# A change to a kernel

A Trainium2 kernel in raw Bass. Each change is traced through the code before it is run; then its result is given, and at the end why.

## The inputs

From the reference program:

~~~python
D_MODEL = 1024
BATCH = 1
SEQ = 512
DEPTH = 2
GRID_W = 64
CHUNK = 128
Q_BLOCK = 128
D_A = D_MODEL // 2
H_A = 8
HD_A = D_A // H_A
D_B = D_MODEL // 2
HEAD_DIM = 64
H_B = D_B // HEAD_DIM
KV_HEADS = 2
Q_PER_KV = H_B // KV_HEADS
D_KV = KV_HEADS * HEAD_DIM
ROPE_AXIS_DIM = HEAD_DIM // 2
ROPE_THETA = 10000.0
EPS = 1e-6
SPLITS = (D_A, D_A, D_A, D_B, D_KV, D_KV, D_B)
D_IN = sum(SPLITS)
D_MIX = D_A + D_B
DEPTH_2 = 1
N_META = 16
BLOCK = 128
PAD = BLOCK - N_META
SB_HEADS = 8
SB_WIDTH = SB_HEADS * HEAD_DIM
SWA_Q_HEADS = 16
SWA_KV_HEADS = 2
SWA_GROUP = SWA_Q_HEADS // SWA_KV_HEADS
SWA_WIDTH = SWA_Q_HEADS * HEAD_DIM
SWA_KV_WIDTH = SWA_KV_HEADS * HEAD_DIM
WINDOW = 128
RMS_EPS = 1e-6
SPLITS_2 = (SB_WIDTH, SB_WIDTH, SB_WIDTH, SWA_WIDTH, SWA_KV_WIDTH, SWA_KV_WIDTH, SB_WIDTH, SWA_WIDTH, D_MODEL, D_MODEL)
IN_COLS = sum(SPLITS_2)
_drawn_inputs = setup_inputs
def setup_inputs(seed=0):
    out = dict(first_inputs(seed))
    for name, value in second_inputs(seed + 1).items():
        if name != "x":
            out[name + "_2"] = value
    return out
def setup_inputs(seed=0):
    import zlib
    import numpy as np
    out = dict(_drawn_inputs(seed))
    spreads = {}
    factors = {'ln_a_b': 3.499,
     'q_norm_g': 8.0,
     'k_norm_g': 8.0,
     'meta_tokens_2': 4.277,
     'norm_gain_2': 8.0,
     'attn_sinks_2': 8.0,
     'final_norm_gain_2': 2.711}
    for name, (base, spread) in spreads.items():
        noise = np.random.default_rng([zlib.crc32(name.encode()), seed]).standard_normal(out[name].shape)
        drawn = base * np.exp(spread * noise) if base else spread * noise
        out[name] = __import__('jax').numpy.asarray(drawn.astype(out[name].dtype))
    for name, factor in factors.items():
        out[name] = (out[name] * factor).astype(out[name].dtype)
    return out
~~~

## The kernel

This version passes the check below. Parts that the changes do not touch are left out, as marked.

~~~python
import numpy as np
import concourse.bass as bass
from concourse import mybir
from contextlib import ExitStack
F32 = mybir.dt.float32
F32R = mybir.dt.float32r
ALU = mybir.AluOpType
ACT = mybir.ActivationFunctionType
AX = mybir.AxisListType
I32 = mybir.dt.int32
P = 128
SEQ, D = 512, 1024
NT, KT = SEQ // P, D // P
HD = 64
# ... lines 15 to 68 left out
Z_AT = [0, 512, 1024, 896]
# ... lines 70 to 73 left out
def insert_dim(ap, pos, n, step=0):
    dims = [list(d) for d in ap.ap]
    dims.insert(pos, [step, n])
    return bass.AP(ap.tensor, ap.offset, dims)
def rows_to_all(dram, offset, n):
    return bass.AP(dram.tensor, offset, [[0, P], [1, n]])
def build(nc, a, out):
    with ExitStack() as ctx:
# ... lines 82 to 163 left out
        small2 = sb("small2", [P, 256], F32, r_gain)
# ... lines 165 to 202 left out
        pw = sb("pw", [P, 4, 2, 130])
# ... lines 204 to 219 left out
        def four_heads(tile, w):
            return tile[:, 2 * (w % 2):2 * (w % 2) + 2, :, :].rearrange("p i e k -> p (i e) k")
# ... lines 222 to 357 left out
        vw_hi, vw_lo, vw_clear = sem("vw_hi"), sem("vw_lo"), sem("vw_clear")
# ... lines 359 to 362 left out
        tw_done = sem("tw_done")
        tw_hi, tw_lo = sem("tw_hi"), sem("tw_lo")
# ... lines 365 to 368 left out
        inv_ready = sem("inv_ready")
        sw_exp = sem("sw_exp")
        pw_ready = sem("pw_ready")
# ... lines 372 to 381 left out
        def _(sp):
            sp.dma_start(x[:, 0, 0:512], a["x"][0, 0:P, 0:512]).then_inc(x_loaded[0], 16)
            sp.dma_start(ident[:], a["ident"]).then_inc(const_loaded, 16)
            with sp.Fori(0, DEPTH) as l:
# ... lines 386 to 390 left out
                def w_in_slab(i):
                    col, w = IN_SLABS[i]
                    if i in HALF_K:
                        at_ = (col // 512 * 512 + (col // 256 % 2) * (4 * P * DIN1)) - D * DIN1
                        return bass.AP(a["w_in"].tensor, next_w_in + at_, [[DIN1, P], [P * DIN1, 4], [1, 512]])
                    return bass.AP(a["w_in"].tensor, next_w_in + (col - D * DIN1), [[DIN1, P], [P * DIN1, KT], [1, w]])
                def w_out_slab(i):
                    at_ = 512 * (i // 2) + (i % 2) * (4 * P * D) - D * D
                    return bass.AP(a["w_out"].tensor, next_w_out + at_, [[D, P], [P * D, 4], [1, 512]])
                def slab(i):
# ... lines 401 to 406 left out
                    if i == 0:
                        for piece, loaded in enumerate((first_loaded, w_loaded[0])):
                            at_ = bass.AP(src.tensor, src.offset + 2 * piece * P * DIN1,
                                          [[DIN1, P], [P * DIN1, 2], [1, 512]])
                            sp.dma_start(wide(raw[0])[:, 2 * piece:2 * piece + 2, :], at_).then_inc(loaded, 16)
# ... lines 412 to 440 left out
            def slab2(j):
# ... lines 442 to 444 left out
                if j in HALF_K2:
                    at_, k0 = col // 512 * 512, 4 * (col // 256 % 2)
                    src, dst = src[:, k0:k0 + 4, at_:at_ + 512], wide(raw[j % RING])
# ... lines 448 to 480 left out
        def _(pool):
# ... lines 482 to 499 left out
            with pool.Fori(0, DEPTH) as l:
# ... lines 501 to 511 left out
                for t in range(NT):
                    v = vn_buffer(t)
                    pool.wait_ge(vn_scaled, l * 4 + t + 1)
                    pool.tensor_tensor(v, v, row_gain[:, 0:512], ALU.mult).then_inc(pch, 1)
                    pool.wait_ge(pch, l * 4 + t + 1)
                    pool.tensor_tensor(v, v, row_gain[:, 512:1024], ALU.add).then_inc(vn_biased, 1)
                for c in range(4):
                    zr = zs[64:128, c, :].rearrange("p (k n) -> p k n", k=4)
                    pool.wait_ge(z_copied, l * 8 + 2 * c + 2)
                    pool.tensor_tensor(zr, zr, insert_dim(sbias[64:128, c, :], 1, 4), ALU.add).then_inc(z_biased, 1)
                pool.wait_ge(out_summed, l * 8 + 4)
                pool.tensor_tensor(half_mean[:], ssp[:, 0:8:2], eps_tile[:, 0:4], ALU.add).then_inc(pool_step, 1)
                pool.wait_ge(pool_step, l * 15 + 4 + 7)
                out_root(l, 0, 8)
                out_root(l, 1, 9)
                x_root(l, 1, 0, 10)
                x_root(l, 1, 1, 11)
                out_root(l, 2, 12)
                out_root(l, 3, 13)
                x_root(l, 1, 2, 14)
                x_root(l, 1, 3, 15)
            def split2_lo(j):
                s, n = j % RING, SLABS2[j][2]
                pool.wait_ge(whi_done, DEPTH * SLABS + j + 1)
                pool.tensor_tensor(wlo[s][:, 0:n, :], raw[s][:, 0:n, :], whi[s][:, 0:n, :].bitcast(F32),
                                   ALU.subtract).then_inc(slab_split, 1)
            pool.wait_ge(meta_sq, 1)
            m = small2[0:META, 0:1]
            pool.tensor_tensor(m, m, eps_tile[0:META, 0:1], ALU.add).then_inc(meta_step, 1)
            pool.wait_ge(meta_step, 1)
            pool.tensor_tensor(small2[0:META, 1:2], m, minus_half[0:META, 0:1], ALU.pow).then_inc(meta_root, 1)
            pool.wait_ge(slab_split, DEPTH * SLABS + 2 * RING)
            def split2_hi(j, h):
                s, n = j % RING, SLABS2[j][2]
                pool.wait_ge(sp_lo, 2 * h + 4)
                pool.wait_ge(whi_done, DEPTH * SLABS + j)
                pool.wait_ge(w_loaded[s], 16 * (DEPTH * SLABS // RING + j // RING + 1))
                pool.wait_ge(unit_done, DEPTH * UNITS + CREDIT + UNITS_BY_SLAB2[j - 2])
                pool.tensor_copy(whi[s][:, 0:n, :], raw[s][:, 0:n, :]).then_inc(whi_done, 1)
            split2_lo(2)
            pool.memset(kmp[:].bitcast(F32), 0.0).then_inc(km_clear, 1)
            for j in range(3, 6):
                split2_lo(j)
            split2_hi(6, -1)
            split2_hi(7, 2)
            split2_hi(8, 3)
            split2_hi(9, 5)
            pool.wait_ge(sp_lo, 16)
            pool.wait_ge(slab_split, DEPTH * SLABS + RING + 9)
            split2_lo(9)
            pool.wait_ge(sbo_done, 8)
            pool.memset(v_meta[0:96, :], 0.0).then_inc(vw_clear, 1)
            for j in range(10, 18):
                if j in (13, 14):
                    continue
                if j == 15:
                    pool.wait_ge(slab_split, DEPTH * SLABS + RING + j)
                split2_lo(j)
                if j == 12:
                    pool.wait_ge(tokw_copied, 3)
                    pool.wait_ge(vw_clear, 1)
                    pool.tensor_tensor(v_step[:, 1:, :], tokw[:, 1:, 1152:1280], tokw[:, 0:3, 1152:1280], ALU.subtract)\
                        .then_inc(v_step_ready, 1)
                    pool.tensor_tensor(v_step[:, 0, :], tokw[:, 0, 1152:1280], v_meta[:], ALU.subtract)\
                        .then_inc(v_step_ready, 1)
            def values_low(lo, v, hi, copy_):
                return pool.tensor_tensor(lo[:, :, :, copy_, :], v.rearrange("p t (g d) -> p t g d", g=2),
                                          hi[:, :, :, copy_, :].bitcast(F32), ALU.subtract)
            pool.wait_ge(vw_hi, 1)
            for copy_ in range(2):
                values_low(step_lo, v_step[:], step_hi, copy_).then_inc(vw_lo, 1)
            pool.wait_ge(vw_hi, 2)
            pool.wait_ge(tw_done, 10)
            for copy_ in range(2):
                values_low(before_lo[:, 0:1], insert_dim(v_meta[:], 1, 1), before_hi[:, 0:1], copy_)
                values_low(before_lo[:, 1:], tokw[:, 0:3, 1152:1280], before_hi[:, 1:], copy_).then_inc(vw_lo, 1)
            def window_out_lo(w):
                n, u = turn_of(w)
                q = slice(n * P, n * P + P)
                pool.wait_ge(yw_hi, w + 1)
                pool.tensor_tensor(qw[:, 4 * u + 1:4 * u + 4:2, q], yw[:, w % 2], qw[:, 4 * u:4 * u + 4:2, q].bitcast(F32),
                                   ALU.subtract).then_inc(ysw_ready, 1)
            def part_low(j, n, parts, hi_part):
                s, k = j % RING, slice(2 * n, 2 * n + 2)
                pool.wait_ge(hi_part, n + 1)
                ins = pool.tensor_tensor(wlo[s][:, k, :], raw[s][:, k, :], whi[s][:, k, :].bitcast(F32), ALU.subtract)
                if n == parts - 1:
                    ins.then_inc(slab_split, 1)
            def window_own_low(w):
# ... lines 601 to 620 stand in the diff
                    part_low(20, BRANCH_LOW.index(w + 1), 2, branch_hi)
            window_out_lo(15)
            for j in range(22, len(SLABS2)):
                if j in DVE_SLABS or j == 36:
                    continue
                if j - 1 in DVE_SLABS:
                    pool.wait_ge(slab_split, DEPTH * SLABS + RING + j)
                split2_lo(j)
            for t in range(NT):
                if t == 3:
                    pool.wait_ge(fin_sq, 4)
                    first = small2[:, 16:17]
                    pool.tensor_tensor(first, first, eps_tile[:, 0:1], ALU.add).then_inc(last_sum, 1)
                    pool.wait_ge(last_sum, 1)
                pool.wait_ge(fin_sq, t + 1 + t // 3)
                m = small2[:, 8 + t:9 + t]
                pool.tensor_tensor(m, m, small2[:, 16:17] if t == 3 else eps_tile[:, 0:1], ALU.add)\
                    .then_inc(pool_step, 1)
                pool.wait_ge(pool_step, 4 + 15 * DEPTH + t + 1)
                pool.tensor_tensor(small2[:, 12 + t:13 + t], m, minus_half[:, 0:1], ALU.pow).then_inc(fin_root, 1)
        N_DCH = a["N_DCH"]
        @block.scalar
        def _(act):
            act.dma_start(x[:, 0, 512:], a["x"][0, 0:P, 512:]).then_inc(x_loaded[0], 16)
            act.dma_start(norm_gain[:], rows_to_all(a["norm_gains"], 0, D)).then_inc(norm_loaded, 16)
            def split_hi(l, i):
                n = i % SLABS
                w = IN_SLABS[n][1] if n < len(IN_SLABS) else 256
                s = i % RING
                act.wait_ge(w_loaded[s], l * (8 * SLABS) + 16 * (i // RING) + 16)
                before = UNITS_BY_SLAB[n - RING] + UNITS * (i // SLABS - (n < RING))
                act.wait_ge(unit_done, l * UNITS + before + CREDIT)
                if n == len(IN_SLABS):
                    act.activation(whi[s][:, 0:4, :], raw[s][:, 0:4, :], ACT.Copy).then_inc(mix_slab_hi, 1)
                    act.activation(whi[s][:, 4:8, :], raw[s][:, 4:8, :], ACT.Copy).then_inc(whi_done, 1)
                    return
                act.activation(whi[s][:, :, 0:w], raw[s][:, :, 0:w], ACT.Copy).then_inc(whi_done, 1)
            def first_slab_hi(l, i, piece):
                if piece == 0:
                    act.wait_ge(first_loaded, l * 16 + 16 * (i // SLABS) + 16)
                    act.wait_ge(unit_done, l * UNITS + UNITS_BY_SLAB[SLABS - RING] + UNITS * (i // SLABS - 1) + CREDIT)
                else:
                    act.wait_ge(w_loaded[0], l * (8 * SLABS) + 16 * (i // RING) + 16)
                k = slice(4 * piece, 4 * piece + 4)
                act.activation(whi[0][:, k, :], raw[0][:, k, :], ACT.Copy).then_inc(whi_done if piece else first_hi, 1)
            def transposed_x(l, ahead, t):
                for half in range(2):
                    act.wait_ge(tr_done, l * 45 + ahead * 45 + 2 * t + half + 1)
                    act.activation(hhi[:, 4 * half:4 * half + 4, t * P:t * P + P],
                                   ps[:, 2 * t + half, :].rearrange("p (k n) -> p k n", k=4), ACT.Copy)\
                       .then_inc(h_hi, 1)
            ROOT = D ** -0.5
            def sum_x(l, ahead, t):
                act.activation(junk[:], x[:, t, :], ACT.Square, scale=ROOT, accum_out=ss[:, t:t + 1])\
                    .then_inc(x_summed, 1)
                act.wait_ge(x_summed, l * 4 + ahead * 4 + t + 1)
            def load_x(t):
                act.dma_start(x[:, t, :], a["x"][0, t * P:t * P + P, :]).then_inc(x_loaded[t], 16)
            load_x(1)
            act.wait_ge(x_loaded[0], 32)
            sum_x(0, 0, 0)
            act.wait_ge(x_loaded[1], 16)
            sum_x(0, 0, 1)
            load_x(2)
            first_slab_hi(0, 0, 0)
            load_x(3)
            transposed_x(0, 0, 0)
            first_slab_hi(0, 0, 1)
            act.dma_start(rope[:], a["rope1"].rearrange("c (t p) d -> p c t d", p=P)).then_inc(rope_loaded, 16)
            transposed_x(0, 0, 1)
            split_hi(0, 1)
            for t in (2, 3):
                act.wait_ge(x_loaded[t], 16)
                sum_x(0, 0, t)
            transposed_x(0, 0, 2)
            for l in range(DEPTH):
                transposed_x(l, 0, 3)
                def q_copy(t):
                    act.wait_ge(unit_done, l * UNITS + CREDIT + TILE_UNITS[t])
                    act.activation(tok[:, t, 0:512], ps[:, t, :], ACT.Copy)
# ... lines 701 to 861 left out
            def copy(o, i, scale=1.0):
                return act.activation(o, i, ACT.Copy, scale=scale)
            act.wait_ge(meta_loaded, 16)
            act.activation(junk[0:META, :], meta_row[:], ACT.Square, scale=ROOT, accum_out=small2[0:META, 0:1])\
# ... lines 866 to 870 left out
            for t in range(NT):
                unit(TILE_UNITS[t] + (t >= 2))
                copy(stacked_values(t, 0), by_pairs(ps[:, t, :])).then_inc(sv_hi, 1)
# ... lines 874 to 881 left out
            def qk_parts(i):
# ... lines 883 to 886 left out
                for e in range(2):
                    r = slice(64 * e, 64 * e + 64)
                    if i % 2 == 0:
                        for half in range(2):
                            last = copy(qsb[64 * half:64 * half + 64, 2 * (c % 2) + e, 0, :], ps[r, f, :], HD ** -0.5)
                    else:
                        last = copy(ksb[r, 2 * (c % 2) + e, :], ps[r, f, :])
                    last.then_inc(qk_hi, 1)
            def meta_keys_hi(n):
                act.wait_ge(kt_done, n + 1)
                act.wait_ge(km_clear, 1)
                for e in range(2):
                    r = slice(64 * e, 64 * e + 64)
                    last = copy(own_columns(kmp[r, 4 * n + e:4 * n + 4:2, :], n), meta_key_columns(n)[r])
                last.then_inc(km_hi, 1)
# ... lines 902 to 916 left out
            def terms_hi(h):
                if h:
                    act.wait_ge(terms_read, h)
                for n in range(2):
                    act.wait_ge(sp_done, 2 * h + n + 1)
                    copy(piece_of(spr[:, 0, :], n), piece_of(sp_[:, h % 2, :], n)).then_inc(sp_hi, 1)
            def copy_low_part(h):
                d, other = (slice(64 * e, 64 * e + 64) for e in (h % 2, 1 - h % 2))
                act.wait_ge(sbo_done, h + 1)
                copy(ymain[d, h // 2, :], ps[other, stick_bank(h, 2), :]).then_inc(sbo_copied, 1)
# ... lines 927 to 930 left out
            gate_terms(1)
            for h in range(8):
                if 1 <= h < 7:
                    stick_terms(h + 1, 1)
                for n in range(2):
                    act.wait_ge(z_summed, 2 * h + n + 1)
                    act.wait_ge(sp_lo, 2 * h + n + 1)
                    act.activation(piece_of(sp_[:, h % 2, :], n), piece_of(scores(h), n), ACT.Exp).then_inc(w_exp, 1)
                if h == 0:
                    stick_terms(1, 1)
                if h < 7:
                    stick_terms(h + 1, 0)
                    if h == 1:
                        meta_keys_hi(1)
                    terms_hi(h + 1)
                    if h < 4:
                        qk_parts(QK_LATER[h])
                    if h in (4, 5):
                        gate_terms(h - 2)
                    copy_low_part(h)
            zm = ps[:, META_BANK, :]
            act.wait_ge(z_made, 8)
            copy(zraw[:], zm).then_inc(zraw_copied, 1)
            link(act.activation(spm[:], zm, ACT.Abs))
            link(act.activation(spm[:], spm[:], ACT.Exp, scale=-1.0))
            act.activation(spm[:], spm[:], ACT.Ln, bias=1.0).then_inc(ln_meta, 1)
            act.wait_ge(sp_meta, 1)
            copy(sprm[:, 0, :], spm[:]).then_inc(sprm_hi, 1)
            act.wait_ge(sbo_done, 8)
            unit(28)
            for i in (1, 0):
                copy(tokw[:, 2 * i:2 * i + 2, 1024:1280],
                     ps[:, 1 - i, :].rearrange("p (t n) -> p t n", t=2)).then_inc(tokw_copied, 1)
            copy_low_part(7)
            unit(29)
            copy(tokm[:, 0, 0:P], ps[0:META, 2, 0:P])
            copy(v_meta[96:P, :], ps[32:64, 2, P:2 * P]).then_inc(tokm_copied, 1)
            act.wait_ge(meta_z, 1)
            act.activation(spm[:], spm[:], ACT.Exp).then_inc(meta_exp, 1)
            act.wait_ge(whi_done, DEPTH * SLABS + 10)
            split2(10)
            def values_high(hi, v):
                for copy_ in range(2):
                    last = copy(hi[:, :, :, copy_, :], v.rearrange("p t (g d) -> p t g d", g=2))
                return last
            for half in range(2):
                split2(11 + 2 * half)
                if half == 1:
                    act.wait_ge(v_step_ready, 2)
                    values_high(step_hi, v_step[:]).then_inc(vw_hi, 1)
                for t in range(NT):
                    unit(29 + 8 * half + 4 + t + 1)
                    copy(tokw[:, t, 512 * half:512 * half + 512], ps[:, t, :]).then_inc(tokw_copied, 1)
                split2(12 + 2 * half)
            def tokens_transposed_hi(p):
                i = (p + 8) % 10
                act.wait_ge(tw_done, p + 1)
                b = ps[:, 4 + p % 2, :]
                if i < 8:
                    copy(qw[0:64, 2 * i, :], b[0:64], HD ** -0.5)
                    copy(qw[64:128, 2 * i + 1, :], b[64:128], HD ** -0.5).then_inc(tw_hi, 1)
                else:
                    cols = slice(META, META + SEQ) if i == 8 else slice(0, META)
                    for g in range(2):
                        for half in range(2):
                            last = copy(kw[64 * half:64 * half + 64, 0, g, cols],
                                        b[64 * g:64 * g + 64, 0:SEQ if i == 8 else META])
                    last.then_inc(tw_hi, 1)
            for c in range(8):
                unit(45 + c + 1)
                if c >= 2:
                    act.wait_ge(gate_done, 4 + c - 1)
                act.activation(tgz(c), ps[:, 6 + c % 2, :], ACT.Tanh, scale=0.5).then_inc(z_tanh, 1)
                for p in TURNS_AT[c]:
                    tokens_transposed_hi(p)
                if c % 2 == 1 and c < 7:
                    split2(15 + c // 2)
            act.wait_ge(rope2_done, 5)
            act.wait_ge(vw_lo, 2)
            values_high(before_hi[:, 0:1], insert_dim(v_meta[:], 1, 1))
# ... lines 1011 to 1016 stand in the diff
            def window_exp(w):
                act.wait_ge(bias_ready, w + 1)
                if w >= 2:
                    act.wait_ge(tw_done, 10 + (w - 2) + 1)
                for c in range(4):
                    m = 4 * (w % 2) + c
                    last = act.activation(four_heads(pw, w)[:, c, 0:P + 1], four_scores(w)[:, c, 0:P + 1], ACT.Exp,
# ... lines 1024 to 1031 stand in the diff
                o = gate_tile(i % 2 + 2 * (i // 4), i // 2 % 2)
                act.activation(o, ps[:, 7, :], ACT.Tanh, scale=0.5).then_inc(g_tanh, 1)
            def part_hi(j, n, parts, hi_part):
                s, k = j % RING, slice(2 * n, 2 * n + 2)
                if n == 0:
                    act.wait_ge(w_loaded[s], 16 * (DEPTH * SLABS // RING + j // RING + 1))
                    act.wait_ge(unit_done, base + UNITS_BY_SLAB2[j - 2])
                ins = act.activation(whi[s][:, k, :], raw[s][:, k, :], ACT.Copy)
                ins.then_inc(hi_part, 1)
                if n == parts - 1:
                    act.wait_ge(hi_part, parts)
                    act.sem_inc(whi_done, 1)
            def window_out_hi(w):
                n, u = turn_of(w)
                act.wait_ge(swo_read, w + 1)
                copy(qw[:, 4 * u:4 * u + 4:2, n * P:n * P + P], yw[:, w % 2]).then_inc(yw_hi, 1)
            merge_tanh(0)
            for w in range(16):
                transposed_hi(w)
                if w == 14:
                    split2(21)
                if w < 14:
                    window_exp(w + 2)
                if w + 1 in GATE_SLAB_HI:
                    part_hi(19, GATE_SLAB_HI.index(w + 1), 4, gate_slab_hi)
                if w + 1 in BRANCH_HI:
# ... lines 1058 to 1063 stand in the diff
            split2(22)
            split2(23)
            for g in range(1, 4):
                j = 17 + 4 * g
                for k in range(2) if g > 1 else (1,):
                    for c in (2 * g, 2 * g + 1):
                        unit(53 + 8 * g + 2 * k + c % 2 + 1)
                        act.wait_ge(merged, c - 1)
                        act.activation(gate_tile(c, k), ps[:, 4 + 2 * k + c % 2, :], ACT.Tanh, scale=0.5)\
                            .then_inc(g_tanh, 1)
                    split2(j + 2 + k)
                split2(j + 4)
                split2(j + 5)
            split2(35)
            split2(36)
            for t in range(3):
                act.wait_ge(sum_ready, t + 1)
                act.activation(junk2, x[:, t, :], ACT.Square, scale=ROOT, accum_out=small2[:, 8 + t:9 + t])\
                    .then_inc(fin_sq, 1)
                act.wait_ge(fin_sq, t + 1)
            for half, at_ in ((0, 16), (1, 11)):
                act.wait_ge(sum_ready, 4 + half)
                act.activation(junk2[:, 0:512], x[:, 3, 512 * half:512 * half + 512], ACT.Square, scale=ROOT,
                               accum_out=small2[:, at_:at_ + 1]).then_inc(fin_sq, 1)
                act.wait_ge(fin_sq, 4 + half)
            act.wait_ge(last_gained, 2)
            act.wait_ge(fin_root, 4)
            act.activation(x[:, 3, 512:], tg[:, 2, :], ACT.Copy, scale=small2[:, 15:16]).then_inc(last_ready, 1)
            act.wait_ge(last_ready, 1)
            act.dma_start(out[0, 3 * P:, 512:], x[:, 3, 512:]).then_inc(out_done, 16)
        @block.vector
        def _(dve):
            def parts(link, hi, lo, src):
                link(dve.tensor_copy(hi, src))
                return dve.tensor_tensor(lo, src, hi.bitcast(F32), ALU.subtract)
            def normalise(l, ahead, t):
                dve.wait_ge(norm_loaded, l * 16 + ahead * 16 + 16)
                dve.wait_ge(norm_root, l * 4 + ahead * 4 + t + 1)
                dve.scalar_tensor_tensor(xs[:, t, :], x[:, t, :], norm_rs[:, t:t + 1], norm_gain[:], ALU.mult,
                                         ALU.mult).then_inc(xs_ready, 1)
            def first_slab_low(l, i, piece):
                if piece == 0:
                    dve.wait_ge(first_hi, l + i // SLABS + 1)
                else:
                    dve.wait_ge(whi_done, l * SLABS + i + 1)
                    dve.wait_ge(slab_split, l * SLABS + RING + i)
                k = slice(4 * piece, 4 * piece + 4)
                dve.tensor_tensor(wlo[0][:, k, :], raw[0][:, k, :], whi[0][:, k, :].bitcast(F32),
                                  ALU.subtract).then_inc(slab_split if piece else first_low, 1)
            def transposed_x(l, ahead, t, halves=(0, 1)):
                for half in halves:
                    dve.wait_ge(h_hi, l * 8 + ahead * 8 + 2 * t + half + 1)
                    k, n = slice(4 * half, 4 * half + 4), slice(t * P, t * P + P)
                    dve.tensor_tensor(hlo[:, k, n], ps[:, 2 * t + half, :].rearrange("p (k n) -> p k n", k=4),
                                      hhi[:, k, n].bitcast(F32), ALU.subtract).then_inc(h_ready, 1)
            def slab_low(l, i):
                s = i % RING
                w = IN_SLABS[i % SLABS][1] if i % SLABS < len(IN_SLABS) else 256
                dve.wait_ge(whi_done, l * SLABS + i + 1)
                dve.wait_ge(slab_split, l * SLABS + RING + i)
                dve.tensor_tensor(wlo[s][:, :, 0:w], raw[s][:, :, 0:w], whi[s][:, :, 0:w].bitcast(F32),
                                  ALU.subtract).then_inc(slab_split, 1)
            FIRST = 0
            dve.sem_inc(x_back, 4)
            normalise(0, 0, 0)
            normalise(0, 0, 1)
            first_slab_low(0, 0, 0)
            transposed_x(0, 0, 0, (0,))
            first_slab_low(0, 0, 1)
            transposed_x(0, 0, 0, (1,))
            transposed_x(0, 0, 1)
            slab_low(0, 1)
            normalise(0, 0, 2)
            normalise(0, 0, 3)
            transposed_x(0, 0, 2)
            for l in range(DEPTH):
                transposed_x(l, 0, 3)
                count = [FIRST]
                def link(ins):
                    count[0] += 1
# ... lines 1144 to 1150 left out
                link(dve.tensor_scalar(qk_gain[:, 0, :], qk_gain[:, 0, :], HD ** -0.5, None, ALU.mult))
                for i in range(2):
                    gain = insert_dim(qk_gain[:, i, :], 1, NT)
                    dve.tensor_tensor(rope_g[:, i, 0], rope[:, 0], gain, ALU.mult)
                    for half in range(2):
                        o, sn = by_half(rope_g[:, i, 1])[:, :, :, half, :], by_half(rope[:, 1])[:, :, :, half, :]
                        last = dve.tensor_tensor(o, sn, by_half(gain)[:, :, :, 1 - half, :], ALU.mult)
                link(last)
                heads = lambda ap: ap.rearrange("p (h d) -> p h d", d=HD)
                def turned(i):
# ... lines 1161 to 1163 left out
                    if i < 4:
                        v = heads(tok[:, i, 0:512])
                        cos = insert_dim(rope_g[:, 0, 0, i, :], 1, 8)
                        v1, v2 = heads(t1[:]), heads(t2[:])
                        for half in range(2):
                            swapped = lambda ap, a: ap.rearrange("p h (x a f) -> p (h x) a f", x=2, a=2)[:, :, a, :]
                            sn = rope_g[:, 0, 1, i, :].rearrange("p (x a f) -> p x a f", x=2, a=2)[:, :, half, :]
                            dve.tensor_tensor(swapped(v2, half).rearrange("p (h x) f -> p h x f", x=2),
                                              swapped(v, 1 - half).rearrange("p (h x) f -> p h x f", x=2),
                                              insert_dim(sn, 1, 8), ALU.mult)
                        link(dve.tensor_tensor(v1, v, cos, ALU.mult))
                    else:
                        v = tok[:, :, 512:640].rearrange("p t (h d) -> p t h d", h=2)
                        v1, v2 = (ap[:].rearrange("p (t h d) -> p t h d", t=4, h=2) for ap in (t1, t2))
                        for h in range(2):
                            for half in range(2):
                                part = lambda ap, a: by_half(ap[:, :, h, :])[:, :, :, a, :]
                                dve.tensor_tensor(part(v2, half), part(v, 1 - half),
                                                  by_half(rope_g[:, 1, 1])[:, :, :, half, :], ALU.mult)
                        link(dve.tensor_tensor(v1, v, insert_dim(rope_g[:, 1, 0], 2, 2), ALU.mult))
# ... lines 1184 to 1186 left out
                    r = insert_dim(r, 2, HD) if i < 4 else insert_dim(r.rearrange("p (t h) -> p t h", h=2), 3, HD)
                    dve.tensor_tensor(v, v1, r, ALU.mult).then_inc(rope_done, 1)
                    dve.wait_ge(rope_done, l * 5 + i + 1)
                def transposed_low(j):
# ... lines 1191 to 1196 left out
                    else:
                        dve.wait_ge(thi_done, l * 46 + 14)
                        for g in range(2):
                            for half in range(2):
                                last = dve.tensor_tensor(kll[64 * half:64 * half + 64, g, :], b[64 * g:64 * g + 64],
                                                         khh[64 * g:64 * g + 64, g, :].bitcast(F32), ALU.subtract)
                        last.then_inc(tlo_done, 1)
                def vn_scale(t):
                    dve.tensor_scalar(vn_buffer(t), ps[:, t, :], mv[:, t, 0:1], vn_rs[:, t:t + 1], ALU.subtract,
                                      ALU.mult).then_inc(vn_scaled, 1)
# ... lines 1207 to 1232 left out
                for lo, hi in ((v_hi_lo[:, :, :, 64:128], v_hi_lo[:, :, :, 0:64]),
                               (v_lo_hi[:, :, :, 0:64], v_lo_hi[:, :, :, 64:128])):
                    last = dve.tensor_tensor(lo, tok[:, :, 640:768].rearrange("p t (g d) -> p t g d", g=2),
                                             hi.bitcast(F32), ALU.subtract)
                last.then_inc(v_ready, 1)
                for t in range(NT):
                    last = dve.bn_aggr(mv[:, t, :], stats[:, t, :])
                last.then_inc(vn_moments, 1)
# ... lines 1241 to 1255 left out
                def split_pair(c):
                    dve.wait_ge(o_read, l * 8 + 2 * c + 2)
                    dve.wait_ge(inverse_used, l * 4 + c + 1)
                    link(dve.scalar_tensor_tensor(yb[:], yb[:], 0.5, gb[:, c, :], ALU.mult, ALU.mult))
                    split(qs[:, 2 * c, :], qs[:, 2 * c + 1, :], yb[:]).then_inc(yb_ready, 1)
                    dve.wait_ge(yb_ready, l * 4 + c + 1)
                def invert_sums(c):
                    dve.wait_ge(exp_done, l * 32 + 8 * c + 8)
                    link(dve.reciprocal(rsum[:, 0:8], pair_sums(psum_e, c)))
                    dve.tensor_copy(inverses[:], insert_dim(rsum[:, 0:8].rearrange("p (e t) -> p t e", e=2), 3, HD))\
                       .then_inc(sums_inverse, 1)
                def scale_gate(c):
                    dve.wait_ge(inverse_turned, l * 4 + c + 1)
                    dve.tensor_tensor(gb[:, c, :], gb[:, c, :], inverse_bank(c), ALU.mult).then_inc(inverse_used, 1)
# ... lines 1270 to 1275 left out
                def gated_mix(h):
                    c = h % 4
                    if h < 4:
# ... lines 1279 to 1281 left out
                        dve.tensor_tensor(zs[:, c, :], zs[:, c, :], ps[:, F_BANK + h % 2, :], ALU.mult)\
                           .then_inc(ug_done, 1)
                    else:
                        dve.wait_ge(ga_tanh, l * 4 + c + 1)
                        dve.scalar_tensor_tensor(eb[:, 0, :], eb[:, 0, :], 1.0, ps[:, F_BANK + h % 2, :],
                                                 ALU.add, ALU.mult).then_inc(ug_done, 1)
                        dve.wait_ge(ug_done, l * 8 + h + 1)
                        dve.scalar_tensor_tensor(zs[:, c, :], zs[:, c, :], 0.5, eb[:, 0, :], ALU.mult, ALU.mult)\
# ... lines 1290 to 1302 left out
                def open_gate(c):
                    dve.wait_ge(gb_tanh, l * 4 + c + 1)
                    dve.scalar_tensor_tensor(gb[:, c, :], eb[:, 1, :], 1.0, gb[:, c, :], ALU.add, ALU.mult)\
# ... lines 1306 to 1316 left out
                def z_even(i):
                    c, half = i // 2, i % 2
                    dve.wait_ge(zp_done, l * 8 + i + 1)
                    dve.tensor_tensor(
                        zs[0:64, c, 256 * half:256 * half + 256].rearrange("p (k n) -> p k n", k=2),
                        ps[0:64, F_BANK + i % 2, :].rearrange("p (k e n) -> p k e n", k=2, e=2)[:, :, 0, :],
                        insert_dim(sbias[0:64, c, :], 1, 2), ALU.add).then_inc(z_done, 1)
# ... lines 1324 to 1365 left out
                def post_scale(t):
# ... lines 1367 to 1369 left out
                    dve.scalar_tensor_tensor(xo[:, t % 2, :].rearrange("p (b n) -> p b n", b=2), ps[:, 2 * t:2 * t + 2, :],
                                             post_rs[:, t:t + 1], row_gain[:].rearrange("p (b n) -> p b n", b=2),
                                             ALU.mult, ALU.mult).then_inc(o_scaled, 1)
# ... lines 1373 to 1405 left out
            def low(lo, src, hi, scale=None):
                if scale is None:
                    return dve.tensor_tensor(lo, src, hi.bitcast(F32), ALU.subtract)
                return dve.scalar_tensor_tensor(lo, src, scale, hi.bitcast(F32), ALU.mult, ALU.subtract)
            dve.wait_ge(meta_root, 1)
            dve.tensor_scalar(meta_row[:], meta_row[:], small2[0:META, 1:2], None, ALU.mult).then_inc(start_done, 1)
# ... lines 1412 to 1415 left out
            dve.tensor_tensor(rows_twice, insert_dim(rows8[:, 0:4], 1, 2), insert_dim(rows8[:, 4:8], 1, 2), ALU.add)
# ... lines 1417 to 1421 left out
            link(dve.tensor_tensor(mm, ps[:, 6, 0:P].rearrange("p (k n) -> p k n", k=KT),
                                   insert_dim(pre_gain[:], 2, META), ALU.mult))
            mm = insert_dim(mm, 2, 4)
# ... lines 1425 to 1429 left out
            def masked(o, i, rows):
                return dve.tensor_tensor(o.rearrange("p (h d) -> p h d", d=HD), i.rearrange("p (h d) -> p h d", d=HD),
                                         insert_dim(rows, 2, HD), ALU.mult)
# ... lines 1433 to 1440 left out
            def stick_gate(c):
                dve.wait_ge(z_tanh, c + 1)
                dve.scalar_tensor_tensor(gate_sb[:, c, :], gate_sb[:, c, :], 2.0, ps[:, GATE_BANK[c], :], ALU.mult,
                                         ALU.mult).then_inc(gate_done, 1)
            def qk_parts(i):
                c, f = i // 2, QK_BANK[i]
                for e in range(2):
# ... lines 1448 to 1450 left out
                    if i % 2 == 0:
                        for half in range(2):
                            last = low(qsb[64 * half:64 * half + 64, slot, 1, :], ps[r, f, :], qsb[r, slot, 0, :],
                                       HD ** -0.5)
                    else:
                        last = low(ksb[o, slot, :], ps[r, f, :], ksb[r, slot, :])
                last.then_inc(qk_lo, 1)
# ... lines 1458 to 1460 left out
            def meta_keys_lo(n):
                dve.wait_ge(km_hi, n + 1)
                for e in range(2):
                    r, o = slice(64 * e, 64 * e + 64), slice(64 - 64 * e, 128 - 64 * e)
                    mine = slice(4 * n + e, 4 * n + 4, 2)
                    last = low(own_columns(kmp[o, mine, :], n), meta_key_columns(n)[r], own_columns(kmp[r, mine, :], n))
                last.then_inc(km_lo, 1)
# ... lines 1468 to 1506 left out
            for h in range(8):
# ... lines 1508 to 1536 left out
                if h == 7:
# ... lines 1538 to 1540 left out
                    dve.tensor_scalar(v_meta[96:P, :], v_meta[96:P, :], rows_of_four[96:P, 3:4], None, ALU.mult)\
# ... lines 1542 to 1554 left out
            def stick_out(c):
# ... lines 1556 to 1559 left out
                link(dve.scalar_tensor_tensor(yb2[:], yb2[:], 0.5, gate_sb[:, c, :], ALU.mult, ALU.mult))
                split(ysb[:, 0, c, :], ysb[:, 1, c, :], yb2[:]).then_inc(ysb_ready, 1)
                dve.wait_ge(ysb_ready, c + 1)
            def rotate(v, cs, sn, rows, sem_):
# ... lines 1564 to 1567 left out
                for half in range(2):
                    dve.tensor_tensor(halves(a2)[:, :, half, :], halves(v)[:, :, 1 - half, :],
                                      insert_dim(sn[:, 32 * half:32 * half + 32], 1, nh), ALU.mult)
                link(dve.tensor_tensor(by_head(a1), by_head(v), insert_dim(cs, 1, nh), ALU.mult))
# ... lines 1572 to 1586 left out
            def tokens_transposed_lo(p):
# ... lines 1588 to 1593 left out
                else:
                    cols = slice(META, META + SEQ) if i == 8 else slice(0, META)
                    for g in range(2):
                        for half in range(2):
                            last = low(kw[64 * half:64 * half + 64, 1, g, cols],
                                       b[64 * g:64 * g + 64, 0:SEQ if i == 8 else META],
                                       kw[64 * g:64 * g + 64, 0, g, cols])
                    last.then_inc(tw_lo, 1)
            for c in range(8):
                dve.wait_ge(z_tanh, 4 + c + 1)
                dve.scalar_tensor_tensor(gate_sw[:, c, :], tgz(c), 1.0, ps[:, 6 + c % 2, :], ALU.add, ALU.mult)\
# ... lines 1605 to 1607 left out
            def transposed_lo(w):
                dve.wait_ge(tw_hi, 10 + w + 1)
                low(pwt[:, 1, 0, :], ps[:, 4 + w % 2, :], pwt[:, 0, 0, :]).then_inc(tw_lo, 1)
                dve.tensor_tensor(by_head(pwt[:, 0, 1, :]), by_head(pwt[:, 0, 0, :].bitcast(F32)),
                                  insert_dim(own_keys.bitcast(F32), 1, 4), ALU.mult).then_inc(window_own_hi, 1)
            def window_out(w):
# ... lines 1614 to 1617 left out
                for e in range(2):
                    r = slice(64 * e, 64 * e + 64)
                    o = ps[r, 6, :].rearrange("p (c e n) -> p c e n", c=2, e=2)[:, :, e, :]
                    last = dve.scalar_tensor_tensor(yw[r, w % 2], o, 0.5, gate_sw[r, 2 * u:2 * u + 2, n * P:n * P + P],
                                                    ALU.mult, ALU.mult)
                last.then_inc(swo_read, 1)
            def window_max(w):
                u, m, z = turn_of(w)[1], 4 * (w % 2), four_scores(w)
                dve.wait_ge(sw_scored, 2 * w + 2)
                link(dve.copy_predicated(z[:, :, 0:P], insert_dim(own_to_query, 1, 4), z[:, :, P:]))
                link(dve.tensor_copy(z[:, :, P:P + 1], insert_dim(sink[:, 4 * u:4 * u + 4], 2, 1)))
                dve.reduce_max(small2[:, 32 + m:36 + m], z[:, :, 0:P + 1], AX.X, negate=True).then_inc(bias_ready, 1)
            def window_norm(w):
                m = 4 * (w % 2)
                dve.wait_ge(sw_exp, 2 * w + 2)
                dve.reciprocal(small2[:, 128 + m:132 + m], small2[:, 64 + m:68 + m]).then_inc(inv_ready, 1)
# ... lines 1634 to 1649 left out
            for g in range(4):
                if g:
                    slab2_low(DVE_SLABS[g])
                for c in (2 * g, 2 * g + 1):
                    dve.wait_ge(g_tanh, 4 * g + 2 + c % 2 + 1)
                    for k in range(2):
                        dve.wait_ge(unit_done, base + 53 + 8 * g + (4 if g else 6) + 2 * k + c % 2 + 1)
                        t = gate_tile(c, k)
                        link(dve.scalar_tensor_tensor(t, t, 1.0, ps[:, 2 * k + c % 2, :], ALU.add, ALU.mult))
                    link(dve.tensor_tensor(mgf[:, :], gate_tile(c, 0), gate_tile(c, 1), ALU.add))
                    link(dve.tensor_scalar(mg[:, 0, c, :], mgf[:, :], 0.5, None, ALU.mult))
# ... lines 1661 to 1664 left out
            def final_norm(t):
                dve.wait_ge(fin_root, t + 1)
                dve.scalar_tensor_tensor(x[:, t, :], x[:, t, :], small2[:, 12 + t:13 + t], row_gain[:], ALU.mult,
                                         ALU.mult).then_inc(fin_ready, 1)
            def last_half(half):
# ... lines 1670 to 1672 left out
                dve.tensor_tensor(o, v, row_gain[:, 512 * half:512 * half + 512], ALU.mult).then_inc(last_gained, 1)
# ... lines 1674 to 1685 left out
            dve.tensor_scalar(x[:, 3, 0:512], mgf[:, :], small2[:, 15:16], None, ALU.mult).then_inc(fin_ready, 1)
        @block.tensor
        def _(pe):
            def product(out_ap, lhi, llo, rhi, rlo, n, first=True, last=True):
                for k in range(n):
                    pe.matmul(out_ap, lhsT=lhi(k), rhs=rhi(k), start=first and k == 0, stop=False, skip_group_check=True)
                    pe.matmul(out_ap, lhsT=lhi(k), rhs=rlo(k), start=False, stop=False, skip_group_check=True)
                    m = pe.matmul(out_ap, lhsT=llo(k), rhs=rhi(k), start=False, stop=last and k == n - 1,
# ... lines 1694 to 1713 left out
            with pe.Fori(0, DEPTH) as l:
# ... lines 1715 to 1720 left out
                def by_token_half(i, half, t, turned_between=None):
# ... lines 1722 to 1724 left out
                    for at_ in (0, 2):
                        if at_ and turned_between is not None:
                            x_transposed(l, 0, turned_between)
                        if (i, t) == (0, 0):
                            pe.wait_ge(*((slab_split, l * SLABS + RING + 1) if at_ else (first_low, l + 1)))
                        m = product(ps[:, t, :], lambda k: hhi[:, 4 * half + at_ + k, t * P:t * P + P],
                                    lambda k: hlo[:, 4 * half + at_ + k, t * P:t * P + P], lambda k: hi[:, at_ + k, :],
                                    lambda k: lo[:, at_ + k, :], 2, first=half == 0 and at_ == 0,
                                    last=half == 1 and at_ == 2)
# ... lines 1734 to 1858 left out
                for i, t, piece in halves_of_two + [(i, t, None) for i, t in whole]:
# ... lines 1860 to 1877 left out
                    for n in range(4) if piece is None else (2 * piece, 2 * piece + 1):
# ... lines 1879 to 1881 left out
                        m = product(o, lambda _: yh[:, tt], lambda _: yl[:, tt], lambda _: hi[:, n, :],
                                    lambda _: lo[:, n, :], 1, first=i % 2 == 0 and n == 0, last=i % 2 == 1 and n == 3)
# ... lines 1884 to 1891 left out
            def tokens_half(j, half, t, turned_between=None):
# ... lines 1893 to 1895 left out
                for at_ in (0, 2):
                    if at_ and turned_between is not None:
                        x_transposed(DEPTH, 0, turned_between)
                    if (j, t) == (0, 0):
                        pe.wait_ge(*((slab_split, DEPTH * SLABS + RING + 1) if at_ else (first_low, DEPTH + 1)))
                    m = product(ps[:, t, :], lambda k: hhi[:, 4 * half + at_ + k, tt],
                                lambda k: hlo[:, 4 * half + at_ + k, tt], lambda k: hi[:, at_ + k, :],
                                lambda k: lo[:, at_ + k, :], 2, first=half == 0 and at_ == 0, last=half == 1 and at_ == 2)
# ... lines 1904 to 1925 left out
            def half_columns(j, half, k_half, out_ap):
                s, cc, k0 = j % RING, slice(P * half, P * half + P), 4 * k_half
                return product(out_ap, lambda k: whi[s][:, k0 + k, cc], lambda k: wlo[s][:, k0 + k, cc],
                               lambda k: hhi[:, k0 + k, :], lambda k: hlo[:, k0 + k, :], 4, first=k_half == 0,
                               last=k_half == 1)
# ... lines 1931 to 1971 left out
            def z_cols(h, j, frm):
                at_ = Z_AT[j] % SEQ
                return ps[:, stick_bank(h, Z_AT[j] // SEQ), at_ + P * (frm - j):at_ + Z_WIDTH[j]]
# ... lines 1975 to 2010 left out
            def stick_sums(h):
                def add(to, j, part, last=False):
                    return pe.matmul(z_cols(h, to, j), lhsT=tri if to == j else tri_rest,
                                     rhs=key_tile(spr[:, part, :], j), start=False, stop=last, skip_group_check=True)
# ... lines 2015 to 2130 left out
            def window_scores(w):
# ... lines 2132 to 2136 left out
                for i in (2 * w, 2 * w + 1):
# ... lines 2138 to 2140 left out
                    if n == 0:
                        pe.matmul(b[:, :, 0:frm], lhsT=ident_r, rhs=insert_dim(mask_pad, 1, 2), start=True, stop=True,
# ... lines 2143 to 2149 left out
            def window_transposed(w):
                pe.wait_ge(tw_lo, max(10, 9 + w))
                pe.wait_ge(pw_ready, w + 1)
                for c in range(4):
                    m = pe.matmul(ps[:, 4 + w % 2, P * c:P * c + P], lhsT=four_heads(pw, w)[:, c, 0:P], rhs=ident[:],
                                  is_transpose=True)
                m.then_inc(tw_done, 1)
            def window_values(w):
# ... lines 2158 to 2160 left out
                pe.wait_ge(vw_lo, 4)
# ... lines 2162 to 2173 left out
            def merge_gate(i, k):
# ... lines 2175 to 2179 left out
                m = product(ps[:, 7, :], lambda _: whi[s][:, k, cc], lambda _: wlo[s][:, k, cc],
                            lambda _: hhi[:, k, :], lambda _: hlo[:, k, :], 1, first=k == 0, last=k == KT - 1)
# ... lines 2182 to 2207 left out
            for part in range(2):
                for e in range(2):
                    cc = slice(P * e, P * e + P)
                    for k in range(4 * part, 4 * part + 4):
                        if e == 0 and k in (0, 4, 6):
                            pe.wait_ge(ysw_ready, {0: 8, 4: 15, 6: 16}[k])
                        m = product(ps[:, 2 + e, :], lambda _: whi[21 % RING][:, k, cc], lambda _: wlo[21 % RING][:, k, cc],
                                    lambda _: qw[:, 2 * k, :], lambda _: qw[:, 2 * k + 1, :], 1, first=k == 0,
                                    last=k == KT - 1)
# ... lines 2217 to 2239 left out
            for i, t in [(i, t) for i in range(2) for t in range(NT)] + LAST_UNITS:
# ... lines 2241 to 2247 left out
                for n in range(4):
# ... lines 2249 to 2251 left out
                    m = product(o, lambda _: mg[:, 0, c, tt], lambda _: mg[:, 1, c, tt], lambda _: hi[:, n, :],
                                lambda _: lo[:, n, :], 1, first=c == 0, last=c == KT - 1)
# ... lines 2254 to 2307 left out
~~~

## The check

Each version is built for the chip and then run in the instruction-level simulator with its race detector on. The run must end, and the outputs must be finite and agree with the reference within bounds. A version can fail by a data race, a semaphore race, a deadlock, NaN or inf, wrong values, a read of memory that it has not written, or a refusal by the build. The simulator fills memory that was never written with NaN and refuses most reads of bytes that still belong to an earlier tile. The race detector takes semaphore waits and drains, with what follows from them, as order. Queue order serves between TensorE's matmuls and transposes, except in the row-tile case below; on another engine it does not order a compute instruction's write after an earlier compute instruction's read, whatever the distance. It also counts as data races, when nothing orders them, two engines on one PSUM bank and 32-partition quadrant, reads included; two matmuls from different row tiles of one tiling mode into one bank and quadrant; and two Pool instructions in which different Q7 cores both read or both write the same 16 partitions, the cores being counted from each operand's start partition. A wait on an engine's compute instruction covers its earlier compute instructions. Most reads of SBUF or PSUM bytes last written under another tensor's name are refused, padding included.

## Change 1, to the kernel above

~~~diff
--- before.py
+++ after.py
@@ -601,20 +601,11 @@
                 pool.wait_ge(tw_lo, 10 + w + 1)
                 pool.tensor_tensor(by_head(pwt[:, 1, 1, :]), by_head(pwt[:, 1, 0, :].bitcast(F32)),
                                    insert_dim(own_keys.bitcast(F32), 1, 4), ALU.mult).then_inc(window_own_lo, 1)
-            def window_normalised(w):
-                p4 = four_heads(pw, w)[:, :, 0:P]
-                at_ = 128 + 4 * (w % 2)
-                pool.wait_ge(inv_ready, w + 1)
-                pool.tensor_tensor(p4, p4, insert_dim(small2[:, at_:at_ + 4], 2, P), ALU.mult).then_inc(pw_ready, 1)
-            window_normalised(0)
-            window_normalised(1)
             split2_lo(18)
             for w in range(16):
                 window_own_low(w)
                 if w:
                     window_out_lo(w - 1)
-                if w < 14:
-                    window_normalised(w + 2)
                 if w + 1 in GATE_SLAB_LOW:
                     part_low(19, GATE_SLAB_LOW.index(w + 1), 4, gate_slab_hi)
                 if w + 1 in BRANCH_LOW:
@@ -1011,6 +1002,8 @@
             values_high(before_hi[:, 1:], tokw[:, 0:3, 1152:1280]).then_inc(vw_hi, 1)
             def transposed_hi(w):
                 act.wait_ge(tw_done, 10 + w + 1)
+                if w == 0:
+                    act.wait_ge(vw_lo, 4)
                 if w:
                     act.wait_ge(swo_done, w)
                 copy(pwt[:, 0, 0, :], ps[:, 4 + w % 2, :]).then_inc(tw_hi, 1)
@@ -1024,8 +1017,16 @@
                                           bias=small2[:, 32 + m:33 + m], accum_out=small2[:, 64 + m:65 + m])
                     if c % 2:
                         last.then_inc(sw_exp, 1)
+            def window_normalised(w):
+                p4, at_ = four_heads(pw, w), 128 + 4 * (w % 2)
+                act.wait_ge(inv_ready, w + 1)
+                for c in range(4):
+                    last = copy(p4[:, c, 0:P], p4[:, c, 0:P], small2[:, at_ + c:at_ + c + 1])
+                last.then_inc(pw_ready, 1)
             window_exp(0)
             window_exp(1)
+            window_normalised(0)
+            window_normalised(1)
             split2(18)
             def merge_tanh(i):
                 unit(54 + i)
@@ -1058,6 +1059,8 @@
                     part_hi(20, BRANCH_HI.index(w + 1), 2, branch_hi)
                 if w:
                     window_out_hi(w - 1)
+                if w < 14:
+                    window_normalised(w + 2)
                 if w + 1 in GATE_ENDS:
                     merge_tanh(1 + GATE_ENDS.index(w + 1))
             window_out_hi(15)
~~~

### Trace

1. The diff, hunk by hunk.
- Pool: `window_normalised` and its 16 calls go, each with a wait on `inv_ready` and an increment of `pw_ready`. `split2_lo(18)` moves up.
- Act, `transposed_hi`: for w == 0 a wait `vw_lo >= 4` is added before `pwt` is written.
- Act: a new `window_normalised(w)` scales four 128x128 blocks of `pw` in place by columns of `small2`. Calls 0 and 1 stand before `split2(18)`.
- Act loop: call w + 2 for w < 14, after `window_out_hi(w - 1)` and before `merge_tanh`.

2. Operands. `four_heads(pw, w)` takes two of four i entries, hence four heads of 130 elements; `p4[:, c, 0:P]` is [128,128]. The scale is `small2[:, at_+c:at_+c+1]`, [P,1]: columns 128..131 for even w, 132..135 for odd w. The Trainium skill page "ScalarE: Activation LUTs" allows a per-partition pointer scale. The kernel also uses Copy with `scale=small2[:, 15:16]`. Everything is in SBUF; no shape or engine rule is broken, and no space is added.

3. Counts. Calls 0, 1 and 2..15 are 16 calls, each incrementing `pw_ready` once on its fourth copy. PE waits w + 1: 1, 2, ... 16. The last increment covers the three earlier copies. Only Act now increments this semaphore, so no mixed counting arises.

4. Does the read of `pw` see the exponentials, given that Act order alone is insufficient? `window_exp(w)` increments `sw_exp` at c = 1 and 3. `window_norm(w)` waits 2w+2, then increments `inv_ready`; Act waits w+1. For w=0: 2 then 1; w=7: 16 then 8; w=15: 32 then 16. The exponentials and reciprocals are both complete. Column 128 is not touched by the scaling.

5. Is slot reuse ordered? `window_exp(w+2)` rewrites the slot of w and waits `tw_done >= 10+w+1`. PE reaches that count after `pw_ready >= w+1`, so the Act scaling and PE transpose are both done. For w=13, exp(15) waits 24, reached after `pw_ready` 14. DVE rewrites the reciprocals of slot w in `window_norm(w+2)` only after `sw_exp` 2w+6, which follows the same wait. `small2[64+m]` is likewise safe: `inv_ready` w+1 precedes `pw_ready` w+1.

6. What did Pool order supply before? Pool ran `values_low(before_lo...)` ahead of its first normalisation, so `pw_ready` 1 implied those reads. If `pwt` shares bytes with one of their tensors, the first writes need that order. The allocations are left out. Act now waits `vw_lo` 4, and each loop increments twice, 2 + 2. `transposed_lo(0)` waits `tw_hi` 11 from Act and inherits it; Pool's own `pwt[:, 1, 1, :]` write waits `tw_lo` from DVE.

7. Can that wait block? Pool needs `vw_hi` 2 and `tw_done` 10. Act increments `vw_hi` the second time before `window_exp(0)`, and its `tw_hi` work for turns 0..9 is earlier. No return edge from the loop is printed.

8. `yw` and later `pwt` reuse: Pool still runs `window_own_low(w)` after `window_out_lo(w-2)`, so removing the normalisation between them does not change that relation. The consuming waits in `window_values` are left out, but are unchanged.

9. Does `merge_tanh(0)` lose the order after `values_low`? It waits `unit(54)`. Pool still performs `split2_lo(18)` after `values_low`; the gate's exact slab wait is omitted. Which slab feeds this unit is not printed, so this order is not settled here.

10. Cycles. Before `split2(18)` Act needs `inv_ready` 1 and 2, hence `sw_exp` 2 and 4, both already issued. Pool formerly needed those inverses before slab 18's low part too, so they cannot need that low part. Could DVE place norm(1) behind work needing `transposed_hi(0)`? That order is left out. In a middle trip, w=6: Act issues transposed_hi(6), exp(8), out_hi(5), then waits `inv_ready` 9, requiring `sw_exp` 18, already issued. PE's next transpose, 7, needs `pw_ready` 8, issued in trip 5. Last call, w=13, waits 16 after exp(15). Printed lines form no loop.

11. The riskiest new access is Act's in-place scaling of `pw`, closed by `act.wait_ge(inv_ready, w + 1)`; the remaining exposure is the unseen DVE and PE order, where an early Act wait could hang. The forecast is a pass.

Verdict before the run: it passes the check (chance of passing: 82 in 100).

### Result

The version passed the check.

## Why change 1 passed

A near version failed with a data race:

~~~text
RaceCondition: Single-core race (core 0)
WRITE(pwt_130) without proper synchronization with prior op READ(tokw_127) which is Pool instruction #124, but this WRITE is only synchronized with Pool instructions through #120.
Prior Instruction I-701 :  PL TensorTensor out=[dt.float32r@before_lo_129_set+320:[[1024, 128], [128, 6], [1, 64]]] in=[dt.float32@tokw_127_set+1152:[[5120, 128], [1280, 3], [1, 128]], dt.float32@before_hi_123_set+320:[[1024, 128], [128, 6], [1, 64]]] op=AluOpType.subtract  update:S[vw_lo]++1
[cut]
~~~

From that version to this one:

~~~diff
--- before.py
+++ after.py
@@ -1003,4 +1003,6 @@
             def transposed_hi(w):
                 act.wait_ge(tw_done, 10 + w + 1)
+                if w == 0:
+                    act.wait_ge(vw_lo, 4)
                 if w:
                     act.wait_ge(swo_done, w)
~~~

The easiest place to break was the first write of `pwt`. Before the change, Pool ran the last `values_low` calls, then `window_normalised(0)`, which incremented `pw_ready`. PE waited for `pw_ready` 1 before its transposes raised `tw_done` to 11, and Act waited for 11 before `copy(pwt[:, 0, 0, :], ...)`. That chain put Pool's reads before the write.

With the scaling on Act, `pw_ready` no longer says anything about Pool's last `values_low` calls. The near version lacked `act.wait_ge(vw_lo, 4)`. Its message names a WRITE to `pwt_130` against a READ of `tokw_127` by Pool instruction #124, with synchronization only through #120. The Pool instruction writes `before_lo` at offset 320, the `copy_ = 1` call of the second loop. That call raises `vw_lo` to 4, since the two loops increment twice each. The writer is likely the Act copy for w = 0; the cut message does not print it. The deciding rule comes from the message: the two names conflict, and the write needs an order after that read.

The moved scaling has its own orders. `inv_ready` w + 1 follows `sw_exp` 2w + 2, so exponentials and reciprocals are complete. `window_exp(w + 2)` waits for `tw_done` 10 + w + 1, after PE has read the scaled slot.

The trace in hindsight. The forecast was right. Step 6 decided it: it found the order lost with Pool's normalisation and closed it with `vw_lo` 4. The overlap of `pwt` was only an "if" in step 6, because the allocations are left out; the near version's message confirms it for `tokw`. Step 9 rested on the omitted slab wait of the gate, and step 10 left the DVE and PE order open. The pass settles, in the simulator, that the run ends and that no race was reported there; it settles nothing about the chip.

To carry over. When work moves from one engine to another, list which earlier instructions of the old engine its semaphore also covered, and check that each first write into possibly shared bytes still waits for the last of those reads.
